# A change to a kernel

A Trainium2 kernel in raw Bass. Each change is traced through the code before it is run; then its result is given, and at the end why.

## The inputs

From the reference program:

~~~python
D_MODEL = 2048
BATCH = 1
SEQ = 256
DEPTH = 1
EPS = 1e-6
NSA_HEAD_DIM = 128
NSA_HEADS = D_MODEL // 256
NSA_KV_GROUPS = 2
NSA_HPG = NSA_HEADS // NSA_KV_GROUPS
NSA_WIDTH = NSA_HEADS * NSA_HEAD_DIM
NSA_KV_WIDTH = NSA_KV_GROUPS * NSA_HEAD_DIM
CMP_BLOCK = 32
CMP_STRIDE = 16
SLC_BLOCK = 64
SLC_TOPK = 16
WINDOW = 512
Q_BLOCK = 128
SEL_BIG = 1e6
RWKV_HEAD_DIM = 64
RWKV_HEADS = D_MODEL // 128
RWKV_WIDTH = RWKV_HEADS * RWKV_HEAD_DIM
W_RANK = 64
A_RANK = 64
G_RANK = 160
LNX_EPS = 64e-5
NSA_COLS = NSA_WIDTH + 6 * NSA_KV_WIDTH + 3 * NSA_HEADS
RWKV_COLS = 3 * RWKV_WIDTH + W_RANK + A_RANK + G_RANK
IN_COLS = NSA_COLS + RWKV_COLS
MIX_WIDTH = NSA_WIDTH + RWKV_WIDTH
MEM_TOKENS = 256
MEM_HEADS = 4
MEM_HEAD_DIM = D_MODEL // MEM_HEADS
N_GROUPS = 4
EXPERTS_PER_GROUP = 8
N_EXPERTS = N_GROUPS * EXPERTS_PER_GROUP
TOP_K_INNER = 2
EXPERT_FF = 256
kernel_name = "hymba_nsa_rwkv7_hiermoe_layer"
~~~

The reference program's inputs, by name, type and shape:

~~~text
x: float32 [1, 256, 2048]
mem: float32 [1, 256, 2048]
ln1_g: float32 [1, 2048]
w_in: float32 [1, 2048, 5944]
cmp_pos_k: float32 [1, 32, 128]
cmp_w1_k: float32 [1, 4096, 128]
cmp_w2_k: float32 [1, 128, 128]
cmp_pos_v: float32 [1, 32, 128]
cmp_w1_v: float32 [1, 4096, 128]
cmp_w2_v: float32 [1, 128, 128]
nsa_norm_g: float32 [1, 1024]
rwkv_mu: float32 [1, 3360]
rwkv_w0: float32 [1, 1024]
rwkv_w_up: float32 [1, 64, 1024]
rwkv_a0: float32 [1, 1024]
rwkv_a_up: float32 [1, 64, 1024]
rwkv_g_up: float32 [1, 160, 1024]
rwkv_k_k: float32 [1, 1024]
rwkv_k_a: float32 [1, 1024]
rwkv_r_k: float32 [1, 16, 64]
rwkv_lnx_g: float32 [1, 1024]
rwkv_lnx_b: float32 [1, 1024]
w_out: float32 [1, 2048, 2048]
ln_mem_g: float32 [1, 2048]
ln2_g: float32 [1, 2048]
wq_mem: float32 [1, 2048, 2048]
wk_mem: float32 [1, 2048, 2048]
wv_mem: float32 [1, 2048, 2048]
wo_mem: float32 [1, 2048, 2048]
ln3_g: float32 [1, 2048]
router_group_w: float32 [1, 2048, 4]
router_group_b: float32 [1, 4]
router_expert_w: float32 [1, 2048, 32]
router_expert_b: float32 [1, 32]
moe_w_gate: float32 [1, 32, 2048, 256]
moe_w_up: float32 [1, 32, 2048, 256]
moe_w_down: float32 [1, 32, 256, 2048]
lnf_g: float32 [2048]
~~~

## The kernel

This version passes the check below. Parts that the changes do not touch are left out, as marked.

~~~python
from contextlib import ExitStack
import concourse.bass as bass
from concourse import mybir
F32 = mybir.dt.float32
F32R = mybir.dt.float32r
I32 = mybir.dt.int32
ALU = mybir.AluOpType
ACT = mybir.ActivationFunctionType
AX = mybir.AxisListType
P = 128
T, D = 256, 2048
NT = T // P
NC = D // P
EPS = 1e-6
HD = 128
NH, NG = 8, 2
# ... lines 17 to 23 left out
SIDES = (tuple(zip(HEADS, HEADS)), tuple(zip(HEADS, HEADS[::-1])))
# ... lines 25 to 39 left out
class Progress:
    def __init__(self, sem, steps):
        self.sem, self.steps, self.n = sem, list(steps), 0
        self.value = {k: i + 1 for i, k in enumerate(self.steps)}
        assert len(self.value) == len(self.steps)
    def at(self, key):
        return self.sem, self.value[key]
    def mark(self, key):
        assert self.steps[self.n] == key, (self.steps[self.n], key)
        self.n += 1
        return self.sem, 1
def decoder_layer(nc, x_in, mem, ln1_g, w_in, cmp_pos_k, cmp_w1_k, cmp_w2_k, cmp_pos_v, cmp_w1_v,
# ... lines 52 to 56 left out
    with ctx:
        def sem(name):
            return ctx.enter_context(nc.semaphore(name))
# ... lines 60 to 64 left out
        def over(name, at, *dims, dtype=F32R):
            return nc.alloc_sbuf_tensor_at(name, [P, *dims], dtype, offset=arena_base + 4 * at)
# ... lines 67 to 87 left out
        hT_at = fixed.at
        hT = fixed.take(NC, T)
        concat_at = fixed.at
# ... lines 91 to 104 left out
        x_slot = over("tokens", start, NT, D, dtype=F32)
        r1 = Region(start, ARENA)
        qT = r1.take(NH, T)
        kvc = r1.take(4, T)
# ... lines 109 to 128 left out
        first_square_junk = over("first_square_junk", -(-r1.at // 8) * 8, NT, D, dtype=mybir.dt.bfloat16)
# ... lines 130 to 143 left out
        HI = 47744
        assert r1.at <= HI
        piece_at = [2 * UN, 2 * UN + 2 * PW, 3 * UN, 3 * UN + 2 * PW, HI + 8 * T, HI - 2 * PW - 384]
        blk = over("compress_blocks", piece_at[-1], 2, CMP, 32, dtype=F32)
        r1.at = piece_at[4] + 2 * PW
# ... lines 149 to 151 left out
        zer = over("zeros", r1.at, P)[:, :]
        r1.take(P)
        diag_at = r1.at
        dg = over("norm_diagonals", diag_at, NT, P, dtype=F32)
# ... lines 156 to 158 left out
        kmT = r2.take(NC, T)
        vm = r2.take(NT, D)
        keep2 = r2.at
        biasw = r2.take(2, T)
        hc = r2.take(2, 32)
        hc2 = r2.take(2, 32)
        hc3 = r2.take(2, 32)
        w2 = r2.take(2, P)
        kcmp = r2.take(32)
        vcmp = r2.take(2, P)
        sm_at = r2.at
        sm = r2.take(2, 2 * T + 16)
        pr = r2.take(2, 2 * T + 16)
        pT = r2.take(2, 5, P)
        ya = r2.take(NT, NH * HD)
        w1_home = (kmT.rearrange("p c t -> p (c t)"), over("compress_v_weights", sm_at, UN, dtype=F32)[:, :])
        assert sm_at + UN <= r2.at
        mxs = r2.take(2, 4)
# ... lines 177 to 184 stand in the diff
        rwkv_hi = over("rwkv_outputs_hi", start, NC // 2, T)
        square_junk = over("square_junk", start + NC // 2 * T, NT, D, dtype=mybir.dt.bfloat16)
        assert start + NC * T <= nsa_end
        x = r3.take(NT, D)
        x_end = r3.at
        mp = r3.take(2, 2, T)
        mpT = r3.take(2, 2, T)
        mst = r3.take(2, 2, 8)
        query_factor, query_minus = r3.take(2), r3.take(2)
        oT = concatT
        qmT = over("memory_queries", start, NC, T, dtype=F32)
        HU = UN // 2
        entries_end = start + NC * 2 * T
        assert entries_end + NT * 2 * T <= keep2 - UN
        units_at = (keep2 - UN, 0, UN, 2 * UN, 3 * UN, concat_at, ARENA - UN, hT_at)
        expert_unit = [over(f"expert_unit{i}", at, UN, dtype=F32)[:, :] for i, at in enumerate(units_at)]
        h3 = over("h3_by_chunk", start, NC, 2, NT, P)
        hs = over("entries_by_expert", start, NC, 2 * T, dtype=F32)
        r5 = Region(x_end, ARENA - UN)
        lnp, rb = r5.take(NC), r5.take(36)
        hs_pair = over("pair_entries", -(-r5.at // 8) * 8, NC, P, dtype=F32)
# ... lines 206 to 211 left out
        r5.at = -(-r5.at // 8) * 8
        def take_over(name, *dims):
            v = over(name, r5.at, *dims)
            r5.take(*dims)
            return v
        late_square_junk = over("late_square_junk", entries_end, 2, NT, 512, dtype=mybir.dt.bfloat16)
# ... lines 218 to 220 left out
        tTs = over("hidden_turned", entries_end + 2 * NT * P, 2, 2, P, dtype=F32)
        G = over("slot_onehots", r5.at, NT, 4 * CAP, dtype=F32)
        r5.take(NT, 4 * CAP)
        Gt = over("scatter_onehots", entries_end, 2, NT, P)
        G_all = over("entry_onehots", entries_end, NT, 2 * T)
# ... lines 226 to 243 left out
        lspl = [over(f"loop_split{i}", at, 2, HU) for i, at in
                enumerate((2 * UN, 3 * UN, ARENA - 2 * UN, ARENA - UN))]
        over_hT, over_concat = over("act_over_hT", hT_at, NC, T), over("act_over_concat", concat_at, NC, T)
        lnf = expert_unit[unit_of(NPAIR - 1, 0, 0) % NSLOT][:, 0:D]
        final_junk = over("final_square_junk", units_at[unit_of(NPAIR - 1, 0, 0) % NSLOT] + D, 8, 512,
# ... lines 249 to 275 left out
        bank = [banks[:, i, :] for i in range(8)]
# ... lines 277 to 293 left out
        nsa_order = [[("q", 0)], [("q", 1)], [], [("kc", 0), ("vc", 0), ("q", 2), ("q", 3), ("ks", 0), ("kw", 0),
                                                  ("vs", 0), ("vw", 0)]]
        nsa_col = {("q", i): 256 * i for i in range(4)}
        nsa_col.update({("kc", 0): 1024, ("vc", 0): 1280, ("ks", 0): 1536, ("vs", 0): 1792,
                        ("kw", 0): 2048, ("vw", 0): 2304})
        FIRST = len(units)
        for g in range(NGRP):
            if g + 1 < NGRP:
                rkv(g + 1)
            for key in nsa_order[g]:
                units.append((key, win, nsa_col[key]))
        NW = len(units)
        wkm = wk_mem[0].rearrange("(c p) n -> p c n", p=P)
        wvm = wv_mem[0].rearrange("(c p) n -> p c n", p=P)
        mem_units = [("mk", i) for i in range(8)] + [("mv", i) for i in range(8)]
        for w, i in mem_units:
            units.append(((w, i), wkm if w == "mk" else wvm, i * UC))
        NU = len(units)
        PIECES = 4 * NU
        WPIECES = 4 * NW
        MPIECES = PIECES - WPIECES
        keys = [k for k, _, _ in units]
        index = {k: n for n, k in enumerate(keys)}
# ... lines 317 to 321 left out
        piece_hi, piece_lo, piece_read = sem("piece_hi"), sem("piece_lo"), sem("piece_read")
        s_first = sem("first_unit_low_chunks_loaded")
        s_prm, s_ln1 = sem("params_loaded"), sem("first_gain_loaded")
        s_up = sem("up_loaded")
        s_gates = sem("gate_weights_loaded")
        s_mem = [sem(f"mem_tile{tt}_loaded") for tt in range(NT)]
        s_w2 = sem("w2_loaded")
        s_x = sem("x_loaded")
        x_tile = [sem(f"x_tile{tt}_loaded") for tt in range(NT)]
        s_w1 = [sem(f"compress_weights{i}_loaded") for i in range(2)]
        s_late = sem("late_params_loaded")
        s_out = sem("out_stored")
        dve_self, act_self, pool_self = sem("dve_self"), sem("act_self"), sem("pool_self")
        class Chain:
            def __init__(self, eng, s):
                self.eng, self.s, self.n = eng, s, 0
            def __call__(self, ins):
                self.n += 1
# ... lines 340 to 346 stand in the diff
        act_c = Progress(sem("act_params"), ["tm"])
        LV = range(1, 6)
        FLIPPED = ((0, 1), (0, 2), (1, 2), (0, 1), (0, 1))
        def away(lv, c):
            return sum(c in chunks for chunks in FLIPPED[:lv - 1]) % 2
        def inverse_at(lv, c, pi):
            return 4 * (pi ^ away(lv, c)) + c if lv else 2 * c + pi
        def turned_inverse_at(lv, c, pi):
            if lv == 0:
                return 2 * c + pi
            same = c in FLIPPED[lv - 1]
            return 4 * same + 2 * sum((d in FLIPPED[lv - 1]) == same for d in range(c)) + pi
        def level_banks(lv):
            return [2 + 2 * ((lv - 1 + i) % 3) for i in range(3)]
        TURNED = (lambda g: ("trb", g, 0), lambda g: ("trb", g, 1), lambda g: ("trv", g), lambda g: ("Z0", g))
        pe_rw = Progress(sem("pe_rwkv"), [
# ... lines 363 to 369 left out
        act_rw = Progress(sem("act_rwkv"), [
# ... lines 371 to 374 left out
        dve_rw = Progress(sem("dve_rwkv"), [
# ... lines 376 to 382 left out
        pool_rw = Progress(sem("pool_rwkv"), [
# ... lines 384 to 390 left out
        act_n = Progress(sem("act_norm"), [k for n in NORMS + ("nf",) for k in ([("n1", q, tt) for tt in range(NT) for q in ("sq", "sqrt")]
                                               if n == "n1" else ([] if n in SUMMED else [(n, "sq")]) + [(n, "sqrt")])])
        dve_n = Progress(sem("dve_norm"), [k for n in NORMS for k in
# ... lines 394 to 400 left out
        act_h1 = Progress(sem("tokens_hi"), range(8))
        act_mh = Progress(sem("mem_hi"), range(8))
        dve_ml = Progress(sem("mem_lo"), range(8))
        pe_n = Progress(sem("pe_norm"), [(n, f) for n in NORMS for f in range(fills[n])])
        HT = [(h, tt) for h in range(NH) for tt in range(NT)]
        NHT = len(HT)
        pe_a = Progress(sem("pe_nsa"), ["h", "sum", "kv"] + [
# ... lines 408 to 410 left out
        dve_a = Progress(sem("dve_nsa"), ["cube", "gelu", "kcmp"] + [
            k for i in range(NHT) for k in (("m", i), ("p", i))])
        act_a = Progress(sem("act_nsa"), ["hcw", "hc", "th"] + [
# ... lines 414 to 416 left out
        pool_a = Progress(sem("pool_nsa"), ["blk"])
# ... lines 418 to 425 left out
        def loop_source(wv_, n, i, s):
            if n == 1:
                return wv_[:, :, bass.ds((2 * i + s) * UC, UC)]
            k = NC // 2 * (s ^ (n == 0))
            return wv_[:, k:k + NC // 2, bass.ds((2 * i) * UC, WC)]
# ... lines 431 to 434 left out
        pe_m = Progress(sem("pe_mem"), [k for w, h in MEM_ORDER
                                        for k in ([(w, h, 0), (w, h, 1)] if w == "s" else [(w, h)])])
        dve_m = Progress(sem("dve_mem"), [k for h in range(MH) for k in
                                          [("m", h, 0), ("m", h, 1), ("p", h, 0), ("p", h, 1)]])
        act_m = Progress(sem("act_mem"), [k for w, h in MEM_ORDER
# ... lines 440 to 446 left out
        pe_r = Progress(sem("pe_router"), ["flat", "logits", "pos", "cnt"])
        dve_r = Progress(sem("dve_router"), ["flat", "h3lo", "goh", "chosen", "routed", "gd", "all0", "all", "base", "posm", "m2", "ovi", "weights"])
        act_r = Progress(sem("act_router"), [("h3hi", i) for i in range(NLU // 2)] + ["flat", "ge", "e2"])
# ... lines 450 to 474 left out
        def part(f):
# ... lines 476 to 479 left out
        GAPS.append(32 * NW - sum(GAPS))
        def raw_unit(n):
            if keys[n] == "misc2":
                return slot(n % 2)[:, 0:NC * 56].rearrange("p (c n) -> p c n", n=56)
            return unit_kc(n % 2)
        def raw_piece(p):
            n, i = divmod(p, 4)
            if keys[n] == "misc2" or keys[n][0] in TOKMAJOR:
                return raw_unit(n)[:, 4 * i:4 * i + 4, :]
            return raw_unit(n)[:, 8 * (i % 2):8 * (i % 2) + 8, i // 2 * P:i // 2 * P + P]
        def piece_buffer(p):
            m = p - WPIECES
            if m < NPW:
                return pieces[p % NPW]
            return pieces[NPW if m % NPB == NPW else (WPIECES + m % NPB) % NPW]
        def piece_earlier(p):
            return p - (NPW if p < WPIECES + NPW else NPB)
        def piece_turn(p):
            return {1: 1, 3: 2}[p] if p < 4 else p - 1
        def read_turn(p):
            return {1: 3, 2: 2}.get(p, p + 1)
        def piece_half(p, part):
            n = p // 4
            if keys[n] == "misc2":
                return piece_buffer(p)[:, part, 0:4 * 56].rearrange("p (c n) -> p c n", n=56)
            return piece_buffer(p)[:, part, :].rearrange("p (c n) -> p c n", n=UC if keys[n][0] in TOKMAJOR else P)
# ... lines 506 to 517 left out
        def h3_part(part, tt, i):
            return h3[:, :, part, tt, P // PAIRS * i:P // PAIRS * (i + 1)]
# ... lines 520 to 527 left out
        def _(sp):
            def load(n):
                key, src, c0 = units[n]
                if n >= 2:
                    sp.wait_ge(piece_lo, 4 * (n - 2) + 2)
                    if n == 2:
                        sp.wait_ge(*pool_c.at(("first", 2)))
                if key == "misc2":
# ... lines 536 to 544 left out
            for half, landed in enumerate((s_first, raw_full[0])):
# ... lines 546 to 572 left out
            for n in range(2, NW):
# ... lines 574 to 579 left out
            load(NW)
            for i, (w) in enumerate((cmp_w1_k, cmp_w1_v)):
                sp.dma_start(w1_home[i].rearrange("p (l f) -> p l f", l=CMP),
                             w[0].rearrange("(l d) f -> d l f", d=HD)).then_inc(s_w1[i], 16)
            for i, w in enumerate((cmp_w2_k, cmp_w2_v)):
                sp.dma_start(w2[:, i, :], w[0]).then_inc(s_w2, 16)
            for n in range(NW + 1, NU):
                load(n)
            def load_unit(expert, kind, i, full):
                if kind < 2:
                    for gu, src in enumerate((moe_w_gate, moe_w_up)):
                        w = src[0, bass.ds(expert, 1)].rearrange("e (p c) n -> p (e c) n", p=P)
                        sp.dma_start(gate_up_unit(i)[:, gu], w[:, kind * (NC // 2):kind * (NC // 2) + NC // 2, :])\
                            .then_inc(full, 16)
                else:
                    w = moe_w_down[0, bass.ds(expert, 1)].rearrange("e (c p) n -> p (e c) n", p=P)
# ... lines 596 to 600 left out
            for n, (_, w) in enumerate(LOOPS):
                wv_ = w.rearrange("(c p) n -> p c n", p=P)
                if n == 0:
                    for s in range(2):
                        sp.wait_ge(piece_lo, 4 * (NU - 2 + s) + 2)
# ... lines 606 to 700 left out
            with sp.If(nov > 0):
                with sp.Fori(0, ROUNDS - 1) as r:
                    with sp.Fori(0, NPAIR) as j:
                        v = r * NPAIR + j
                        sp.wait_ge(over_done, v + 1)
                        for kind in range(3):
                            for e in range(2):
                                load_unit(j * 2 + e, kind, 2 * kind + e + 1, over_full)
            for f in range(8):
                tt, q = divmod(f, 4)
                cs = slice(q * (D // 4), q * (D // 4) + D // 4)
                sp.wait_ge(*dve_n.at(("nf", "out", f)))
                sp.dma_start(out[0, tt * P:tt * P + P, cs], x[:, tt, cs]).then_inc(s_out, 16)
            sp.wait_ge(s_out, 128)
        @block.tensor
        def _(pe):
# ... lines 717 to 732 stand in the diff
                if key == "misc2":
                    c = 4 * (r // 8) + r % 8
                    if r % 8 >= 4:
                        return
                    for t, (x_, w_) in enumerate(PASSES):
                        mm = pe.matmul(b[0:56, 0:T], w(w_)[:, c % 4, :], hidden_x(x_, c),
                                       start=c + t == 0, stop=c == NC - 1 and t == 2)
                    if r % 8 == 3:
                        mm.then_inc(piece_read, 1)
                    return
                if key[0] in TOKMAJOR:
                    if r == 0:
                        pe.matmul(b2(n % 2, 4), zer, bc(zer.unsqueeze(1), 4, P), start=True, stop=False)
                    half = k % 8 // 4
                    c = 4 * (p % 4) + k % 4
                    for x_, w_ in PASSES:
                        mm = pe.matmul(b[:, half * UC:half * UC + UC], hidden_x(x_, c)[:, half * P:half * P + P],
                                       w(w_)[:, k % 4, :], start=False, stop=r == 2 * NC - 1 and x_ == 1)
                else:
                    half, c = divmod(r, NC)
                    for t, (x_, w_) in enumerate(PASSES):
                        mm = pe.matmul(b[:, half * T:half * T + T], w(w_)[:, k % 8, :], hidden_x(x_, c),
                                       start=c + t == 0 and n > 0, stop=c == NC - 1 and t == 2 and n + half > 0)
                if k % 8 == 7:
                    mm.then_inc(piece_read, 1)
            def pieces_of(p):
                return lambda part: piece_half(p, part)
            filling = Filling(GAPS, 0, 32 * NW)
# ... lines 761 to 763 left out
            def norm_transpose(name, f, src, by, free, place=part):
# ... lines 765 to 773 left out
            def token_transpose(name, f, added, free):
                tt, c4 = part(f)
                pe.wait_ge(out_loop, added + f + 3)
# ... lines 777 to 790 left out
            def first_products(c0, passes):
                for c in range(c0, c0 + 4):
                    for x_, w_ in passes:
                        mm = pe.matmul(bank[0][:, 0:T], piece_half(0, w_)[:, c, :], hidden_x(x_, c), start=False, stop=False)
# ... lines 795 to 800 left out
            first_products(0, PASSES[0:2])
            first_transpose(6)
            pe.wait_ge(*act_h1.at(3))
            first_products(4, PASSES[0:2])
            first_transpose(7)
            first_products(0, PASSES[2:])
            first_products(4, PASSES[2:]).then_inc(piece_read, 1)
# ... lines 808 to 816 left out
            for n in range(FIRST):
                if n:
                    gap()
                if n == FIRST - 2:
                    pe.wait_ge(*act_proj.at("misc2"))
# ... lines 822 to 838 left out
            for g in range(NGRP):
# ... lines 840 to 885 left out
                def turned(lv, b):
                    for n in range(4):
                        for pi in range(2):
                            for r, o in SIDES[pi]:
                                if lv < 3:
                                    l, rr = BK[r, n % 2, pi, chunk(2 * lv - 2 + n // 2)], ident[r, r]
                                elif lv == 3:
# ... lines 893 to 897 left out
                for lv in LV:
# ... lines 899 to 905 left out
                    for c in range(NCH):
                        for pi in range(2):
                            e, s = divmod(inverse_at(lv, c, pi), 4)
# ... lines 909 to 920 left out
                    if lv < 5:
                        for c in range(NCH):
                            for pi in range(2):
                                e, s = divmod(inverse_at(lv, c, pi), 4)
# ... lines 925 to 931 left out
                    for c_pair in zip(*flipped_last):
                        for pi in range(2):
                            for c in c_pair:
                                e, s = divmod(turned_inverse_at(lv, c, pi), 4)
# ... lines 936 to 941 left out
                for c in range(NCH):
                    tt, c2 = divmod(c, 2)
# ... lines 944 to 1027 left out
            for f in range(8):
                norm_transpose("nm", f, vm, None, lambda i: dve_ml.at(i))
# ... lines 1030 to 1038 left out
            filling2 = Filling(GAPS2, 8 * WPIECES, 8 * PIECES)
# ... lines 1040 to 1051 left out
            def nsa_scores(i):
# ... lines 1053 to 1059 left out
                lhs = qT[:, h, tt * P:tt * P + P]
# ... lines 1061 to 1089 left out
                                  start=n == 0, stop=False)
                        n += 1
                pe.matmul(o, t_[:, 4, :], vcmp[:, h // 4, :], start=False, stop=True)\
                  .then_inc(*pe_a.mark(("o", i)))
            for i in range(NHT + 2):
                if i < NHT:
                    nsa_scores(i)
                    gap2()
                if 0 < i <= NHT:
                    nsa_transposes(i - 1)
                    gap2()
                if i > 1:
                    nsa_values(i - 2)
                    gap2()
            gap2()
            pe.wait_ge(*dve_n.at(("na", "scaled")))
# ... lines 1106 to 1111 stand in the diff
                    pe.wait_ge(out_loop, n * NLU + max(2, 2 * q))
                    for s in range(2):
                        for h in range(2):
                            pe.wait_ge(loop_lo, 4 * q + 2 * (NLU * n + s) + h + 1)
                            pe.wait_ge(src_lo, src_ready[s])
                            for half in range(2):
                                b = bank[2 * (q % 2) + half][:, :]
                                for c in range(NC // 4):
                                    cc = NC // 2 * (s ^ turn) + NC // 4 * h + c
                                    for k, (x_, y_) in enumerate(PASSES):
                                        end = s + h == 2 and c == NC // 4 - 1 and k == 2
                                        mm = pe.matmul(b, src(x_, cc)[:, half * P:half * P + P],
                                                       lspl[2 * s + h][:, y_, c * WC:c * WC + WC],
                                                       start=s + h + c + k == 0, stop=end)
                                if s + h == 2 and half == 0:
                                    mm.then_inc(pe_first, 1)
                        mm.then_inc(pe_loop, 1)
            def turned_part(h, half, c0, passes, first=False, last=False):
                for c in range(c0, c0 + NC // 4):
                    for k, (x_, y_) in enumerate(passes):
                        at = c * UC + half * P
                        mm = pe.matmul(bank[half][:, 0:UC], lspl[h][:, y_, at:at + P], normed(x_, NC // 2 * h + c),
                                       start=first and c + k == 0, stop=last and c == NC // 2 - 1 and k == 2)
                return mm
            def looped_first(n, moved):
# ... lines 1137 to 1141 left out
                turned_part(0, 0, 0, PASSES[0:2], first=True)
                moved(5)
                turned_part(0, 1, 0, PASSES[0:2], first=True)
                for half in range(2):
                    turned_part(0, half, 0, PASSES[2:])
                moved(6)
                pe.wait_ge(src_hi, SRC_N2 + 4)
                for half in range(2):
                    turned_part(0, half, 4, PASSES[0:2])
                moved(7)
                for half in range(2):
                    turned_part(0, half, 4, PASSES[2:])
                pe.wait_ge(loop_lo, 2 * NLU * n + 2)
                for c0 in (0, 4):
                    pe.wait_ge(src_lo, SRC_N2 + (6 if c0 == 0 else 8))
                    for half in range(2):
                        mm = turned_part(1, half, c0, PASSES, last=c0 == 4)
                mm.then_inc(pe_loop, 1)
            def looped_turned(n, src, src_ready):
                for s in range(1, 2):
                    pe.wait_ge(out_loop, n * NLU + s + 1)
                    for h in range(2):
                        pe.wait_ge(loop_lo, 2 * (NLU * n + s) + h + 1)
                        for half in range(2):
                            for c in range(NC // 2):
                                for k, (x_, y_) in enumerate(PASSES):
                                    at = c * UC + half * P
                                    mm = pe.matmul(bank[2 * s + half][:, 0:UC], lspl[2 * s + h][:, y_, at:at + P],
                                                   src(x_, NC // 2 * h + c),
                                                   start=h + c + k == 0, stop=h == 1 and c == NC // 2 - 1 and k == 2)
                    mm.then_inc(pe_loop, 1)
                with pe.Fori(1, NLU // 2) as i:
                    for s in range(2):
                        pe.wait_ge(out_loop, n * NLU + s + 1 + 2 * i)
                        for h in range(2):
                            pe.wait_ge(loop_lo, 4 * i + 2 * (NLU * n + s) + h + 1)
                            pe.wait_ge(src_lo, src_ready[h])
                            for half in range(2):
                                b = bank[2 * s + half][:, 0:UC]
                                for c in range(NC // 2):
                                    for k, (x_, y_) in enumerate(PASSES):
                                        at = c * UC + half * P
                                        mm = pe.matmul(b, lspl[2 * s + h][:, y_, at:at + P], src(x_, NC // 2 * h + c),
                                                       start=h + c + k == 0, stop=h == 1 and c == NC // 2 - 1 and k == 2)
                        mm.then_inc(pe_loop, 1)
            def mixed(x_, c):
                if x_:
                    return over_concat[:, c, :]
                return over_hT[:, c, :] if c < NC // 2 else rwkv_hi[:, c - NC // 2, :]
            def normed(x_, c):
                return (over_concat, over_hT)[x_][:, c, :]
# ... lines 1193 to 1195 left out
            def memory_scores(h):
                if h == 0:
                    pe.wait_ge(out_loop, 2 + 2 * NLU)
                for tt in range(NT):
                    if h >= 2:
                        pe.wait_ge(*act_m.at(("e", h - 2, tt)))
                    for j in range(4):
                        mm = pe.matmul(score_bank(h, tt)[:, 0:T], qmT[:, 4 * h + j, tt * P:tt * P + P],
                                       kmT[:, 4 * h + j, :], start=j == 0, stop=j == 3)
# ... lines 1205 to 1214 left out
            def memory_values(h):
# ... lines 1216 to 1219 left out
                elif h >= 2:
# ... lines 1221 to 1227 left out
            for what, h in MEM_ORDER:
                if what == "s":
                    memory_scores(h)
                elif what == "t":
# ... lines 1232 to 1271 left out
            def gather(c, tiles=range(NT)):
                if c >= 4:
                    pe.wait_ge(act_hs if c % 2 else dve_hs, (c - 4) // 2 + 1)
                for tt in tiles:
                    for part in range(2):
                        mm = pe.matmul(bank[gather_bank(c)][:, :], h3[:, c, part, tt, :], G_all[:, tt, :],
                                       start=tt + part == 0, stop=tt + part == 2)
# ... lines 1279 to 1287 left out
            def pair_slots(p):
# ... lines 1289 to 1294 left out
                elif p:
# ... lines 1296 to 1303 left out
            def gate_up(p, q):
# ... lines 1305 to 1313 left out
                elif p == 1:
                    pe.wait_ge(pool_pair, max(q, 1))
                elif q % 2 == 0:
# ... lines 1317 to 1321 left out
                elif (p, q) in ((0, 0), (1, 0), (0, 2)):
# ... lines 1323 to 1346 left out
            def late_down(p, q):
# ... lines 1348 to 1351 left out
                elif q == 0:
# ... lines 1353 to 1369 left out
            def scatter(p, q):
                for f in (2 * q, 2 * q + 1):
# ... lines 1372 to 1375 left out
                    elif f < 2:
# ... lines 1377 to 1467 left out
        def _(act):
# ... lines 1469 to 1480 left out
            def copy_out(n):
                key = keys[n]
                act.wait_ge(piece_read, 4 * n + 4)
                i = n % 2
                if key == "misc":
                    ins = nc.scalar.copy(zraw[:, 0:2, 1:T + 1], b2(i))
                elif key == "misc2":
                    nc.scalar.copy(zraw[0:32, 3, 1:T + 1], bank[i][0:32, 0:T])
                    ins = A(gate_rows[32:56, :], bank[i][32:56, 0:T], ACT.Tanh, scale=0.5)
                elif key[0] == "rkv":
                    act.wait_ge(*(dve_rw.at(("mix", key[1] - 1)) if key[1] else dve_c.at("mixm")))
                    ins = nc.scalar.copy(zraw[:, 2 * key[2]:2 * key[2] + 2, 1:T + 1], b2(i))
                else:
                    j = key[1]
                    if key[0] in ("vs", "vw"):
                        dst = vsw[:, ("vs", "vw").index(key[0])]
# ... lines 1497 to 1503 stand in the diff
                ins.then_inc(*act_proj.mark(key))
            def ready(func, k):
                A(warmed[:, 2 * k:2 * k + 2], warm, func)
            act.wait_ge(*pool_c.at("warm"))
            ready(ACT.Sqrt, 0)
            for tt in range(NT):
                act.wait_ge(x_tile[tt], 16)
                A(first_square_junk[:, tt, :], x_slot[:, tt, :], ACT.Square, accum_out=rms_s[:, tt:tt + 1])\
                    .then_inc(*act_n.mark(("n1", "sq", tt)))
                act.wait_ge(*dve_n.at(("n1", "var", tt)))
                A(rms_s[:, tt:tt + 1], rms_r[:, tt:tt + 1], ACT.Sqrt).then_inc(*act_n.mark(("n1", "sqrt", tt)))
            act.wait_ge(*dve_c.at("ln1"))
            def normed_hi(name, f, gain, dst, place=part):
                tt, c4 = place(f)
                act.wait_ge(*pe_n.at((name, f)))
                for j in range(4):
                    c = 4 * c4 + j
                    ins = A(dst(c)[:, tt * P:tt * P + P], bank[4 + f % 4][:, j * P:j * P + P], ACT.Copy, scale=col(gain + c))
                return ins
            def chunk_hi(c):
                return hid_hi[c // 8][:, c % 8, :]
            def piece_rounded(p):
                n, i = divmod(p, 4)
                if i == 0 or p == 1:
                    act.wait_ge(raw_full[n % 2], 16 * (n // 2 + 1))
                    if keys[n] == "misc2":
                        act.wait_ge(s_gates, 16)
                if p == WPIECES + NPW:
                    act.wait_ge(*pe_a.at("h"))
                elif piece_earlier(p) >= 0:
                    act.wait_ge(piece_read, read_turn(piece_earlier(p)))
                nc.scalar.copy(piece_half(p, 0), raw_piece(p)).then_inc(piece_hi, 1)
            filling = Filling(GAPS, 0, 32 * NW)
            def gap():
                old, new = filling.step()
                for p in range(old // 8, new // 8):
                    if p + NPW < WPIECES + 4:
                        piece_rounded(p + NPW)
                    if p % 4 == 3:
                        copy_out(p // 4)
# ... lines 1544 to 1556 left out
            for g in range(NGRP):
# ... lines 1558 to 1578 left out
                for lv in LV:
                    if lv < 5:
                        _, x_bank, turned_bank_ = level_banks(lv)
                        act.wait_ge(*pe_rw.at(("X", g, lv, 0)))
                        nc.scalar.copy(X[:, 0].rearrange("p a b c -> p a (b c)"), banks[:, x_bank:x_bank + 2, 0:4 * CH])\
# ... lines 1584 to 1589 left out
                        nc.scalar.copy(dst, banks[:, turned_bank_:turned_bank_ + 2, 0:4 * CH]
# ... lines 1591 to 1594 left out
                for c in range(NCH):
                    if c:
                        act.wait_ge(*pe_rw.at(("Z", g, c)))
                        nc.scalar.copy(flat(Zs), bank[2][:, 0:2 * CH]).then_inc(*act_rw.mark(("Zs", g, c)))
# ... lines 1599 to 1603 left out
                nc.scalar.copy(tA, banks[:, 6:8, 0:T]).then_inc(*act_rw.mark(("ys", g)))
# ... lines 1605 to 1609 left out
                gap()
            for tt in range(NT):
                act.wait_ge(s_mem[tt], 16)
                ins = A(mem_square_junk, vm[:, tt, :], ACT.Square, accum_out=rms_s[:, tt:tt + 1])
                if tt == 0:
                    act_self_(ins)
            ins.then_inc(*act_n.mark(("nm", "sq")))
            root("nm")
            gap()
            gap()
            def mem_split(f0, f1):
                for f in range(f0, f1):
                    normed_hi("nm", f, c_lnm, chunk_hi).then_inc(*act_mh.mark(f))
            filling2 = Filling(GAPS2, 8 * WPIECES, 8 * PIECES)
            def gap2():
                old, new = filling2.step()
# ... lines 1626 to 1633 stand in the diff
                ins = nc.scalar.copy(hcw[:, i, :], bank[2 + i][:, 0:P])
            ins.then_inc(*act_a.mark("hcw"))
            mem_split(4, 8)
            act.wait_ge(*pe_a.at("sum"))
            nc.scalar.copy(flat(hc), bank[2][:, P:P + 64]).then_inc(*act_a.mark("hc"))
            act.wait_ge(*dve_a.at("cube"))
            A(hc3[:, :, 0:2 * NCMP], hc2[:, :, 0:2 * NCMP], ACT.Tanh, scale=0.7978845608028654)\
                .then_inc(*act_a.mark("th"))
            for p in range(WPIECES + 4, WPIECES + NPB):
                piece_rounded(p)
            gap2()
            gap2()
            def rwkv_outputs_hi(h):
                c = slice(NC // 4 * h, NC // 4 * h + NC // 4)
                return nc.scalar.copy(rwkv_hi[:, c, :], concatT[:, NC // 2 + NC // 4 * h:3 * NC // 4 + NC // 4 * h, :])
            SC = HD ** -0.5
            for i in range(NHT + 2):
# ... lines 1651 to 1666 left out
                if 0 < i <= NHT:
# ... lines 1668 to 1675 left out
                    nc.scalar.copy(flat(t_[:, 0:4]).rearrange("p (a b) -> p a b", a=2)[:, :, 0:nk], b2(5)[:, :, 0:nk])
                    nc.scalar.copy(t_[0:NCMP, 4, :], bank[6][0:NCMP, 0:P]).then_inc(*act_a.mark(("t", i - 1)))
# ... lines 1678 to 1680 left out
                if i > 1:
                    h, tt = HT[i - 2]
                    act.wait_ge(*pe_a.at(("o", i - 2)))
                    nc.scalar.copy(ya[:, tt, h * P:h * P + P], bank[7][:, 0:P]).then_inc(*act_a.mark(("o", i - 2)))
# ... lines 1685 to 1690 left out
            def loop_half(s, h):
                nc.scalar.copy(lspl[2 * s + h][:, 0, :], slot(s)[:, h * HU:h * HU + HU]).then_inc(loop_hi, 1)
# ... lines 1693 to 1696 left out
            def squares(i, n):
                for tt in range(NT):
# ... lines 1699 to 1701 left out
                    A(late_square_junk[:, i % 2, tt, :] if n else square_junk[:, tt, bass.ds(i * WC, WC)], x[:, tt, bass.ds(i * WC, WC)], ACT.Square,
                      accum_out=rms_p[:, tt, bass.ds(i, 1)]).then_inc(squared, 1)
            def loop_stream(n, out_copy=False, last=False, square_last=True):
                def step(i, s, weights):
                    if out_copy or weights:
                        act.wait_ge(pe_loop, 2 * i + n * NLU + s + 1)
                    if out_copy:
                        for half in range(2):
                            ins = nc.scalar.copy(qmT[:, bass.ds(4 * i + 2 * s + half, 1), :],
# ... lines 1711 to 1733 left out
            act.wait_ge(piece_read, PIECES - 2)
# ... lines 1735 to 1749 left out
            for what, h in MEM_ORDER:
# ... lines 1751 to 1757 left out
                elif what == "t":
# ... lines 1759 to 1761 left out
                    nc.scalar.copy(flat(mpT[:, h % 2]), turned_bank(h)[:, :]).then_inc(*act_m.mark(("t", h)))
                else:
                    act.wait_ge(*pe_m.at(("o", h)))
                    for j in range(2):
                        ins = nc.scalar.copy(over_concat[:, 4 * h + 2 * j:4 * h + 2 * j + 2, :], b2(output_banks(h)[j]))
# ... lines 1767 to 1779 left out
            nc.scalar.copy(lgT[0:36, :], bank[2][0:36, 0:T]).then_inc(*act_r.mark("flat"))
# ... lines 1781 to 1786 left out
            def gathered(q, first):
# ... lines 1788 to 1791 left out
                for e in range(2):
                    ins = nc.scalar.copy(hs_pair[:, o, e * CAP:e * CAP + CAP], hs[:, o, bass.ds(first[e], CAP)])
# ... lines 1794 to 1796 left out
            def hidden(b):
                return nc.scalar.copy(tTs[:, b, :, :], b2(b, 4)[:, 0:2, :])
            def down_hi(q):
                return nc.scalar.copy(osp[q % 2][:, 0, :], bank[4 + q][:, :])
            def pair_hidden(p):
                act.wait_ge(pe_trh, p + 1)
                hidden(p % 2).then_inc(act_tT, 1)
# ... lines 1804 to 1830 left out
            def square(f):
                q, tt = divmod(f, 2)
# ... lines 1833 to 1847 left out
            with act.If(nov > 0):
                A(warmed[:, 0:2], warm, ACT.Tanh)
                with act.Fori(0, ROUNDS - 1) as r:
                    with act.Fori(0, NPAIR) as j:
# ... lines 1852 to 1856 left out
                        hidden(0).then_inc(over_tT, 1)
# ... lines 1858 to 1871 left out
        def _(dve):
# ... lines 1873 to 1892 left out
            def normed_out(name, f, gcol):
                tt, c4 = part(f)
# ... lines 1895 to 1898 left out
            def normed_lo(f, gain, dst, hi, place=part):
# ... lines 1900 to 1917 left out
            def piece_rest(p):
                dve.wait_ge(piece_hi, piece_turn(p))
                V.tensor_tensor(piece_half(p, 1), raw_piece(p), piece_half(p, 0).bitcast(F32), ALU.subtract)\
                    .then_inc(piece_lo, 1)
            filling, passed, issued = Filling(GAPS, 0, 32 * NW), [0], [NPW]
            def gap(most=PIECES):
                ready = min(passed[0] + NPW, WPIECES + 4, issued[0] + most)
# ... lines 1925 to 1928 left out
            def chunk_hi(c):
                return hid_hi[c // 8][:, c % 8, :]
            for f in range(8):
                dve.wait_ge(*act_h1.at(f))
                normed_lo(f, c_ln1, lambda c: hid_lo[:, c, :], chunk_hi, by_half).then_inc(*dve_n.mark(("n1", "out", f)))
# ... lines 1934 to 1950 left out
            dve.wait_ge(*act_proj.at("misc2"))
# ... lines 1952 to 1962 left out
            for g in range(NGRP):
                def mix(j):
                    dve.wait_ge(*act_proj.at(("rkv", g, j)))
# ... lines 1966 to 2074 left out
                dve.wait_ge(*act_rw.at(("sq2", g)))
                link(V.reciprocal(small_v, small_v))
                V.tensor_copy(by_head(tC), bc(small_v.unsqueeze(2), 8, CH)).then_inc(*dve_rw.mark(("vn", g)))
                dve.wait_ge(*pe_rw.at(("vb", g)))
                link(V.tensor_tensor(tB, tB, b2(4), ALU.mult))
                for pi in range(2):
                    ins = V.tensor_scalar(tB[:, pi, :], tB[:, pi, :], col(c_lg + 2 * g + pi), col(c_lb + 2 * g + pi),
                                          ALU.mult, ALU.add)
                link(ins)
                link(V.tensor_tensor(tB, tB, tI, ALU.add))
                V.tensor_tensor(concatT[:, 8 + 2 * g:10 + 2 * g, :], tB, b2(5), ALU.mult)\
                    .then_inc(*dve_rw.mark(("out", g)))
                gap()
            gap()
            scaled_rows("nm", vm, D)
            gap()
            for p in range(issued[0], WPIECES + 4):
# ... lines 2092 to 2098 stand in the diff
                passed2[0] = filling2.step()[1] // 8
            for f in range(8):
                dve.wait_ge(*act_mh.at(f))
                normed_lo(f, c_lnm, lambda c: hid_lo[:, c, :], chunk_hi).then_inc(*dve_ml.mark(f))
            dve.wait_ge(*act_a.at("hc"))
            link(V.tensor_tensor(hc2v, hcv, hcv, ALU.mult))
            link(V.tensor_scalar(hc2v, hc2v, 0.044715, 1.0, ALU.mult, ALU.add))
            V.tensor_tensor(hc2v, hc2v, hcv, ALU.mult).then_inc(*dve_a.mark("cube"))
            dve.wait_ge(*act_a.at("th"))
            link(V.scalar_tensor_tensor(out=hcv, in0=hc3v, scalar=1.0, in1=hcv, op0=ALU.add, op1=ALU.mult))
            V.tensor_scalar(hcv, hcv, 0.5, None, ALU.mult).then_inc(*dve_a.mark("gelu"))
            dve.wait_ge(*pool_c.at("nsa"))
            dve.wait_ge(*pe_a.at("kv"))
            V.tensor_copy(kcmp[:, 0:2 * NCMP], bank[3][:, 0:2 * NCMP])
            V.tensor_copy(flat(vcmp)[0:NCMP], bank[3][0:NCMP, P:3 * P]).then_inc(*dve_a.mark("kcmp"))
            for p in range(WPIECES + 4, WPIECES + NPB):
                piece_rest(p)
# ... lines 2116 to 2180 left out
            def loop_stream(n, residual=True, last=False):
                def step(i, s, weights):
                    if residual and s == 1:
                        for tt in range(NT):
# ... lines 2185 to 2188 left out
                            xs = x[:, tt, bass.ds(i * WC, WC)]
# ... lines 2190 to 2299 left out
            for tt, key in enumerate(("all0", "all")):
                link(V.tensor_scalar(G_all[:, tt, :], iota_e, last_entry[:, tt:tt + 1], None, ALU.is_equal))
                V.scalar_tensor_tensor(out=G_all[:, tt, :], in0=iota_e, scalar=first_entry[:, tt:tt + 1],
                                       in1=G_all[:, tt, :].bitcast(F32), op0=ALU.is_equal, op1=ALU.add)\
                    .then_inc(*dve_r.mark(key))
# ... lines 2305 to 2353 left out
            def pair_copied(o, first):
                for e in range(2):
                    ins = V.tensor_copy(hs_pair[:, o, e * CAP:e * CAP + CAP], hs[:, o, bass.ds(first[e], CAP)])
# ... lines 2357 to 2363 left out
            def slots(turned, at, b, c0, into):
                V.tensor_copy(Gt[:, into, :, :], bank[turned][:, at:at + 2 * P].rearrange("p (a b) -> p a b", a=2))
                V.tensor_scalar(half_factor[:, into:into + 1], bank[b][:, c0:c0 + 1], 0.5, None, ALU.mult)
                for e in range(2):
                    o = slice(e * CAP, e * CAP + CAP)
                    ins = V.tensor_copy(slot_weight[o, into:into + 1], bank[b][o, c0 + 1 + e:c0 + 2 + e])
# ... lines 2370 to 2378 left out
            def hidden(p):
# ... lines 2380 to 2389 left out
            def added(b, f):
                xs = x[:, f % 2, f // 2 * 512:f // 2 * 512 + 512]
                return TT(xs, xs, bank[b][:, :], ALU.add)
            def add(p, f):
                dve.wait_ge(pe_sc, 8 * p + f + 1)
                added(scatter_bank(f) if p < NPAIR - 2 else last_bank(f), f).then_inc(dve_sc, 1)
# ... lines 2396 to 2416 left out
            hidden(0)
            hidden(1)
            outputs(0)
            for p in range(2, NPAIR):
# ... lines 2421 to 2423 left out
                hidden(p)
            nov = dve.value_load(count_i[0:1, 0:1], min_val=0, max_val=1)
            down(NPAIR - 2, 0)
            for p in (NPAIR - 2, NPAIR - 1):
                for q in range(4):
                    if q < 3:
                        down(p, q + 1)
                    elif p < NPAIR - 1:
# ... lines 2432 to 2434 left out
            with dve.If(nov > 0):
                dve.wait_ge(squared, SUMMED["nf"] - 4)
                V.tensor_copy(osum[:, 0:1], osum[:, 1:2]).then_inc(over_done, 1)
                with dve.Fori(0, ROUNDS - 1) as r:
# ... lines 2439 to 2448 left out
                    with dve.Fori(0, NPAIR) as j:
# ... lines 2450 to 2452 left out
                        V.tensor_copy(round_weights, comb[:, :, bass.ds(j, 1), :].rearrange("p t o c -> p t (o c)"))
                        V.tensor_copy(round_pos, posm[:, :, bass.ds(j * 2, 2)]).then_inc(over_g, 1)
# ... lines 2455 to 2459 left out
                        pair_copied(slice(0, NC), [dve.value_load(base_i[0:1, bass.ds(j * 2 + e, 1)], min_val=0,
# ... lines 2461 to 2468 left out
                        for q in range(4):
                            dve.wait_ge(over_hi, v * 4 + q + 1)
                            down_lo(q).then_inc(over_lo, 1)
                            for f in (2 * q, 2 * q + 1):
                                dve.wait_ge(over_sc, v * 8 + f + 1)
                                added(3 - f % 2, f).then_inc(over_add, 1)
# ... lines 2475 to 2478 left out
            for f in range(8):
                tt, q = divmod(f, 4)
# ... lines 2481 to 2485 left out
        def _(pool):
# ... lines 2487 to 2502 left out
            for k, B in enumerate((2, 4, 8, 16, 32, 64)):
# ... lines 2504 to 2510 left out
            for p in (0, 2):
                link(G_.tensor_copy(piece_half(p, 0), raw_piece(p)))
                G_.tensor_tensor(piece_half(p, 1), raw_piece(p), piece_half(p, 0).bitcast(F32), ALU.subtract)\
# ... lines 2514 to 2557 left out
            pool.wait_ge(*act_proj.at(("vc", 0)))
            for i in range(2):
                G_.memset(blk[:, i, :, 2 * NCMP:], 0.0)
                for n in range(NG):
                    kv = kvc[:, 2 * i + n, :].rearrange("p (m r) -> p m r", r=STRIDE)
# ... lines 2563 to 2598 left out
            def copied_pair(p):
                first = [pool.value_load(base_i[0:1, 2 * p + e:2 * p + e + 1], min_val=0, max_val=2 * T - CAP)
                         for e in range(2)]
                def copied(c0, c1):
                    for e in range(2):
                        ins = G_.tensor_copy(hs_pair[:, c0:c1, e * CAP:e * CAP + CAP], hs[:, c0:c1, bass.ds(first[e], CAP)])
# ... lines 2605 to 2636 left out
def kernel(**inputs):
# ... lines 2638 to 2647 left out
    for i, (shape, dtype) in enumerate(_OUTS):
# ... lines 2649 to 2652 left out
    got = tuple(r.results[0][f"out_{i}_dram"] for i in range(len(_OUTS)))
    return got[0]
~~~

## The check

Each version is built for the chip and then run in the instruction-level simulator with its race detector on. The run must end, and the outputs must be finite and agree with the reference within bounds. A version can fail by a data race, a semaphore race, a deadlock, NaN or inf, wrong values, a read of memory that it has not written, or a refusal by the build. The simulator fills memory that was never written with NaN and refuses most reads of bytes that still belong to an earlier tile.

## Change 1, to the kernel above

~~~diff
--- before.py
+++ after.py
@@ -177,8 +177,13 @@
         sums = r2.take(2, 4)
         coef = r2.take(2, 4)
         assert r2.at <= piece_at[-1]
-        hid_hi = (over("hidden_hi_low_chunks", concat_at, 8, T), over("hidden_hi_high_chunks", HI, 8, T))
-        hid_lo = over("hidden_lo_chunks", hT_at, NC, T)
+        HIDDEN = HI + 8 * T - hT_at
+        hidden = over("hidden_parts", hT_at, HIDDEN)
+        hid_lo = hidden[:, 0:NC * T].rearrange("p (c t) -> p c t", t=T)
+        hid_hi = tuple(hidden[:, at:at + 8 * T].rearrange("p (c t) -> p c t", t=T) for at in (concat_at - hT_at, HI - hT_at))
+        def hidden_both(c):
+            apart = (HI - hT_at - 8 * T if c >= 8 else concat_at - hT_at)
+            return bass.AP(hidden, c * T, [(HIDDEN, P), (apart, 2), (1, T)])
         pieces = [over(f"piece{i}", at, 2, PW) for i, at in enumerate(piece_at)]
         mem_square_junk = over("mem_square_junk", sm_at + UN, D, dtype=mybir.dt.bfloat16)[:, :]
         r3 = Region(keep2, ARENA)
@@ -340,7 +345,8 @@
                 ins.then_inc(self.s, 1)
                 self.eng.wait_ge(self.s, self.n)
         TOKMAJOR = ("vs", "vw", "mv")
-        act_proj = Progress(sem("act_projection_copied"), keys)
+        act_proj = Progress(sem("act_projection_copied"), [k for k in keys if k[0] != "mk"])
+        mk_low, mk_copied = sem("mem_keys_low_sum_copied"), sem("mem_keys_half_copied")
         pool_c = Progress(sem("pool_constants"), ["warm", "clear", "ident", ("first", 0), ("first", 2), "masks", "nsa", "padded", "sums", "moe"])
         pe_c = Progress(sem("pe_params"), ["ln1", "prm", "gates"])
         dve_c = Progress(sem("dve_params"), ["ln1", "prm", "mixm", "gds", "gates"])
@@ -717,16 +723,47 @@
             PASSES = ((0, 0), (0, 1), (1, 0))
             def hidden_x(part, c):
                 return hid_lo[:, c] if part else hid_hi[c // 8][:, c % 8]
+            def key_product(n, i, r):
+                half, c = divmod(r, NC)
+                b, p = bank[half], 4 * n + r // 8
+                if c == 0:
+                    if i:
+                        pe.wait_ge(mk_copied, 2 * i - 1 + half)
+                    else:
+                        pe.wait_ge(*act_proj.at(keys[n - 2 + half]))
+                if i == 0 and r in (0, NC // 2):
+                    pe.wait_ge(*dve_ml.at(3 if r == 0 else 7))
+                if r % 8 == 0:
+                    pe.wait_ge(piece_lo, piece_turn(p))
+                w = lambda part: piece_half(p, part)[:, r % 8, :]
+                if i == 0 and half == 0:
+                    for t, (x_, w_) in enumerate(PASSES):
+                        mm = pe.matmul(b[:, 0:T], w(w_), hidden_x(x_, c), start=c + t == 0, stop=c == NC - 1 and t == 2)
+                    if r % 8 == 7:
+                        mm.then_inc(piece_read, 1)
+                    return
+                def with_both():
+                    return pe.matmul(b.rearrange("p (a b) -> p a b", a=2), w(0), hidden_both(c), start=c == 0, stop=c == NC - 1)
+                if c == 0:
+                    with_both()
+                mm = pe.matmul(b[:, 0:T], w(1), hid_hi[c // 8][:, c % 8], start=False, stop=False)
+                if c:
+                    mm = with_both()
+                if r % 8 == 7:
+                    mm.then_inc(piece_read, 1)
             def product(k):
                 n, r = divmod(k, 2 * NC)
                 key, p = keys[n], k // 8
                 b = bank[n % 2]
-                if r == 0 and n >= 2:
+                if key[0] == "mk":
+                    return key_product(n, key[1], r)
+                if key in (("mv", 0), ("mv", 1)):
+                    if r == 0:
+                        pe.wait_ge(mk_copied, 15 + key[1])
+                elif r == 0 and n >= 2:
                     pe.wait_ge(*act_proj.at(keys[n - 2]))
                 if n == 0 and r == NC // 2:
                     pe.wait_ge(*dve_n.at(("n1", "out", 7)))
-                if n == NW and r in (0, NC // 2):
-                    pe.wait_ge(*dve_ml.at(3 if r == 0 else 7))
                 if k % 8 == 0:
                     pe.wait_ge(*(pool_c.at(("first", p)) if p in (0, 2) else (piece_lo, piece_turn(p))))
                 w = pieces_of(p)
@@ -1106,6 +1143,7 @@
             for f in range(4):
                 norm_transpose("na", f, ya, None, None)
             pe.wait_ge(*act_proj.at(keys[-1]))
+            pe.wait_ge(mk_copied, 16)
             pe.nop().then_inc(out_loop, 2)
             def looped_tokens(n, src, src_ready, turn=0):
                 for q in range(PAIRS):
@@ -1497,7 +1535,7 @@
                     elif key[0] == "mv":
                         dst = vm[:, :, j * UC:j * UC + UC]
                     else:
-                        into, at = {"q": (qT, 2 * j), "kc": (kvc, 0), "vc": (kvc, 2), "mk": (kmT, 2 * j),
+                        into, at = {"q": (qT, 2 * j), "kc": (kvc, 0), "vc": (kvc, 2),
                                     "ks": (ksw, 0), "kw": (ksw, 2)}[key[0]]
                         dst = into[:, at:at + 2, :]
                     ins = nc.scalar.copy(dst, b2(i))
@@ -1626,8 +1664,14 @@
                 for p in range(old // 8, new // 8):
                     if p + NPB < PIECES:
                         piece_rounded(p + NPB)
-                    if p % 4 == 3:
-                        copy_out(p // 4)
+                    n, i = divmod(p, 4)
+                    if keys[n][0] == "mk":
+                        if i % 2:
+                            act.wait_ge(piece_read, p + 1)
+                            j = 2 * keys[n][1] + i // 2
+                            nc.scalar.copy(kmT[:, j, :], bank[i // 2][:, 0:T]).then_inc(mk_low if j else mk_copied, 1)
+                    elif i == 3:
+                        copy_out(n)
             mem_split(0, 4)
             act.wait_ge(*pe_a.at("h"))
             for i in range(2):
@@ -2092,7 +2136,19 @@
                 piece_rest(p)
             hcv, hc2v, hc3v = (t[:, :, 0:2 * NCMP] for t in (hc, hc2, hc3))
             filling2, passed2, issued2 = Filling(GAPS2, 8 * WPIECES, 8 * PIECES), [WPIECES], [WPIECES + NPB]
+            added = [WPIECES]
+            def keys_out(p):
+                n, i = divmod(p, 4)
+                j = 2 * keys[n][1] + i // 2
+                if j == 0:
+                    return
+                dve.wait_ge(mk_low, j)
+                V.tensor_tensor(kmT[:, j, :], kmT[:, j, :], bank[i // 2][:, T:2 * T], ALU.add).then_inc(mk_copied, 1)
             def gap2():
+                for p in range(added[0], passed2[0]):
+                    if p % 2 and keys[p // 4][0] == "mk":
+                        keys_out(p)
+                added[0] = passed2[0]
                 for p in range(issued2[0], min(passed2[0] + NPB, PIECES)):
                     piece_rest(p)
                 issued2[0] = max(issued2[0], passed2[0] + NPB)
~~~

### Trace

1. Hunks in order.
 - Arena: `hid_lo` and `hid_hi` become views of one tensor `hidden` at `hT_at`, with row `HIDDEN = HI + 8*T - hT_at`. `hidden_both(c)` is a hand-built access pattern.
 - Semaphores: the "mk" keys leave `act_proj`; `mk_low` and `mk_copied` are new.
 - PE: `key_product` puts memory key half 0 in bank 0 and half 1 in bank 1. `product` has new waits for mv0 and mv1, and the old `n == NW` wait moves.
 - PE tail: wait `mk_copied >= 16`.
 - ACT `copy_out`: the "mk" entry goes.
 - ACT `gap2`: each odd mk piece copies columns 0:T of its bank to `kmT[:, j]`.
 - DVE: `added`, `keys_out` and an extra loop in `gap2` that adds columns T:2T.

2. Addresses. T=256, NC=16. `hid_lo` chunk c is at c*256. The low hi-view is at `concat_at - hT_at` = 4096, since `hT` takes NC*T words directly before `concat_at`. For c=0 the pair is 0 and 4096: lo chunk 0, hi chunk 0. For c=8, offset 2048 plus `HI - hT_at - 2048` gives `HI - hT_at`, hi chunk 8. For c=15 the second run ends at 3840 + HI - hT_at - 2048 + 256 = HI - hT_at + 2048 = `HIDDEN`, the exact row end. Every byte has its old address, so the writers `normed_hi` and `normed_lo` write the same words under the new tensor.

3. Is the operand legal? Dim 0 steps `HIDDEN`, one row, as the Trainium skill's SBUF page demands; later dims stay in the row. That page also puts a 16-bit limit on a step. The large step is 47744 - 2048 - hT_at = 45696 - hT_at. The line defining the start of `fixed` is left out, but `units_at` lists 0, UN, 2UN, 3UN and `hT_at` as separate expert units with UN=4096, and `piece_at` fills 3UN up to 16384. If `hT_at` is at least 16384, as that layout implies, the step is at most 29312, below 32768. The moving operand has 2*256 = 512 columns and the output is one whole bank of 512 fp32. Both are within limits.

4. Arithmetic. In `with_both`, w_hi times (lo, hi) lands in columns 0:T and T:2T. The w_lo times hi matmul lands in 0:T. Columns 0:T plus T:2T therefore hold all three `PASSES`. At c=0 `with_both` runs first with `start=True` and clears the whole bank; the w(1) matmul then accumulates. For c>0 w(1) comes first without start, and the last matmul of each chunk is `with_both`, which carries `piece_read` at c%8==7. A clear after a partial sum does not occur, because only the first matmul of a half has `start=True` and each half owns its bank. For unit 0 half 0 the ordinary three passes fill only 0:T; ACT copies them, and `keys_out` returns at j == 0. This matches.

5. Bank handover into mk. Does bank[half] match `keys[n-2+half]`? The units are misc, misc2, 4 groups of 3 rkv, and 10 NSA keys: NW=24, even. (The rkv lines are left out; `("rkv", g, j)` and 16 heads give the count.) Unit 22 used bank 0, unit 23 bank 1. Half 0 waits for unit 22's copy, half 1 for unit 23's. Both copies come from the ACT `gap` over the earlier filling, before `gap2`. Closed.

6. Reuse inside mk. Unit i half h waits `mk_copied >= 2i-1+h`. The previous user of that bank is j=2i-2+h, whose completion makes the count j+1 = 2i-1+h. First: i=1,h=0 waits 1, ACT's own increment. i=1,h=1 waits 2, DVE's j=1. Middle: i=4,h=0 waits 7, j=6. Last: i=7,h=1 waits 14, j=13. Then mv0 (n=32, bank 0) waits 15 for j=14, and mv1 (bank 1) waits 16 for j=15. From mv2 on `act_proj.at(keys[n-2])` names mv keys, which remain. All close.

7. Two engines increment `mk_copied`. Can DVE's j=1 increment come before ACT's j=0 one? DVE waits `mk_low >= 1`, raised by ACT's j=1 copy, which follows the j=0 copy on ACT. The Trainium skill's PSUM page calls the ScalarE queue strict FIFO, and its increments fire on completion. So count 1 is always ACT's and counts 2 to 16 are DVE's in order. `mk_low` has ACT as its only writer and DVE waits exactly j. Closed.

8. Data order on banks and kmT. ACT for odd piece p waits `piece_read >= p+1`, the matmul that ends the half. It reads 0:T and writes `kmT[:, j]`. DVE waits `mk_low >= j`, then reads T:2T and updates `kmT[:, j]` in place. ACT and DVE therefore never read one bank together for the same half, and PE returns only after `mk_copied`. ACT may read bank 1 while DVE reads bank 0; those are different banks. `tensor_tensor` has one PSUM input and one SBUF input, which is allowed. `kmT` also held `w1_home[0]`; ACT's first kmT copy follows `act.wait_ge(*pe_a.at("h"))`, as before. PE's later kmT reads are behind the new `mk_copied >= 16`.

9. The `dve_ml` waits. For i == 0, r=0 waits event 3 and r=8 waits event 7, as the removed lines did. Later units follow on the same queue. The high parts are covered because each `normed_lo` waits `act_mh`.

10. Names. In the DVE function `added = [WPIECES]` is later replaced by `def added(b, f)`. `gap2` reads the name at call time; its printed use belongs to the NSA stage and the redefinition stands in the expert stage. `keys_out` is guarded by `keys[p // 4][0] == "mk"`. ACT's mark order skips mk in both `keys` and `copy_out`, so the `Progress` assertion holds.

11. Deadlock question: `keys_out` lags by one gap, because it covers pieces below the `passed2[0]` of the previous step. PE starting an even piece p needs the add of piece p-3. With a = pieces complete before a step, DVE issues adds through a-1 at its matching gap, so PE may start pieces up to a+2 in that step. Trouble needs about 17 or more products in one step, and a DVE block placed between. There are 64 pieces, 512 products. The printed calls are 48 in the head loop plus several around it, about 10 products per gap, barely more than a piece. With a=96 and 10 products PE reaches piece 97 and needs adds through 94 at most. `GAPS2` is left out, so an uneven early gap cannot be excluded, but nothing printed shows one.

12. Does DVE's wait for `mk_low` starve its own `piece_rest`? ACT copies piece p after `piece_rounded(p + NPB)`. Taking NPB=6 from the six buffers, this needs raw unit (p+6)//4, whose load waits for all pieces of the unit two before, at most piece p+1. For p=97: unit 25, needing pieces through 95. DVE has already issued to about passed+5 at its previous gap. The chain has slack unless one step exceeds about five pieces. The final mk adds, at piece 127, are followed by 32 mv pieces of gaps, so all are issued before the end.

13. Weighing. Addresses, bank handovers, counts and sums all close. The riskiest new access is DVE's read of bank columns T:2T while PE wants the bank back, closed by `pe.wait_ge(mk_copied, 2 * i - 1 + half)`. Left over are the unseen `GAPS2` sizes (a possible deadlock) and the unseen `hT_at` (the step limit), neither shown to fail. The forecast is a pass.

Verdict before the run: it passes the check (chance of passing: 79 in 100).

### Result

The version passed the check. It also gave the right result on a Trainium2 chip.

## Why change 1 passed

A near version read memory that it had not written, or went out of bounds:

~~~text
RuntimeError: Attempt to read data for sbuf tensor hidden_lo_and_hi_low_chunks_58 (id: 18) accessed memory that's potentially conflicting with
  - hidden_hi_low_chunks_55 (line 66, 
~~~

From that version to this one (the hunks that bear on the fault; 3 others are left out):

~~~diff
--- before.py
+++ after.py
@@ -178,13 +178,11 @@
         coef = r2.take(2, 4)
         assert r2.at <= piece_at[-1]
-        hid_hi = (over("hidden_hi_low_chunks", concat_at, 8, T), over("hidden_hi_high_chunks", HI, 8, T))
-        hid_lo = over("hidden_lo_chunks", hT_at, NC, T)
-        both_low = over("hidden_lo_and_hi_low_chunks", hT_at, 2, NC, T)
-        apart = HI - hT_at - 8 * T
-        both_high = over("hidden_lo_and_hi_high_chunks", hT_at + 8 * T, apart + 8 * T)
+        HIDDEN = HI + 8 * T - hT_at
+        hidden = over("hidden_parts", hT_at, HIDDEN)
+        hid_lo = hidden[:, 0:NC * T].rearrange("p (c t) -> p c t", t=T)
+        hid_hi = tuple(hidden[:, at:at + 8 * T].rearrange("p (c t) -> p c t", t=T) for at in (concat_at - hT_at, HI - hT_at))
         def hidden_both(c):
-            if c < 8:
-                return both_low[:, :, c, :]
-            return bass.AP(both_high, (c - 8) * T, [(apart + 8 * T, P), (apart, 2), (1, T)])
+            apart = (HI - hT_at - 8 * T if c >= 8 else concat_at - hT_at)
+            return bass.AP(hidden, c * T, [(HIDDEN, P), (apart, 2), (1, T)])
         pieces = [over(f"piece{i}", at, 2, PW) for i, at in enumerate(piece_at)]
         mem_square_junk = over("mem_square_junk", sm_at + UN, D, dtype=mybir.dt.bfloat16)[:, :]
~~~

The place most likely to break is the new moving operand `hidden_both(c)`, which reads a low part and a high part in one matmul. This version cuts `hid_lo`, both `hid_hi` views and that operand from one tensor, `hidden = over("hidden_parts", hT_at, HIDDEN)`, so the bytes are written and read under one name.

The near version kept `hidden_hi_low_chunks` and `hidden_lo_chunks` as written tensors, but read the same addresses through `hidden_lo_and_hi_low_chunks`. The message names that tensor as read and `hidden_hi_low_chunks` as the conflict. It is cut short and gives no instruction pair. Likely the read is the `with_both` matmul and the write is ACT's split of the memory tokens. The deciding rule comes from the message and the check: the simulator refuses most reads, under a new tensor, of bytes last written under another.

The offsets hold too. For c=15 the second run ends at HI - hT_at + 2048, which is `HIDDEN`. Dim 0 steps one row, as the Trainium skill's SBUF page requires.

Bank reuse is kept by `pe.wait_ge(mk_copied, 2 * i - 1 + half)`. Count 1 is ACT's and counts 2 to 16 are DVE's, because DVE first waits for `mk_low`, which ACT raises only after its j=0 copy.

Whether the near version would compute correctly on the chip was not run.

The trace in hindsight. The forecast was right. Step 2 decided it: same addresses under one tensor, ending exactly at the row end. It did not name the refusal of overlapping tensor names as the danger, and step 13 ranked the DVE bank read first.
Step 11 is false in "needs adds through 94 at most": no add is needed before piece 102. Pieces 96 and 98 wait on `act_proj`, piece 100 on ACT's j=0 copy, and piece 102 on the add of piece 99.
Step 12's "needing pieces through 95" holds, given NPB=6: `load(25)` waits for `piece_lo` 94, and `piece_turn(95)` is 94. Steps 3, 11 and 12 also rested on the unprinted `hT_at`, `GAPS2` and `NPB`. The pass settles the doubt over `GAPS2`, and the build and chip run settle the access pattern's step.

To carry over. When one operand must span buffers that were separate tensors at fixed addresses, check that the writers and the new read all use views of one tensor, and that the pattern's last element stays inside its row.
